# A change to a kernel

A Trainium2 kernel in Tile for eight cores. Each change is traced through the code before it is run; then its result is given, and at the end why.

## The inputs

From the reference program:

~~~python
D_MODEL = 1024
BATCH = 1
SEQ = 512
DEPTH = 1
GLA_HEADS = 4
GLA_DK = 128
GLA_DV = 128
GLA_RANK = 16
GLA_TAU = 16.0
GLA_CHUNK = 64
CONV_CH = D_MODEL // 2
CONV_K = 3
SWA_Q_HEADS = 8
SWA_KV_HEADS = 2
SWA_HEAD_DIM = 64
SWA_WINDOW = 128
D_FF = 2816
FFN_CONV_K = 3
N_BRANCH = 3
EPS = 1e-6
MIX_SIZES = (
    GLA_HEADS * GLA_DK,
    GLA_HEADS * GLA_DK,
    GLA_HEADS * GLA_DV,
    GLA_HEADS * GLA_DV,
    GLA_RANK,
    CONV_CH,
    CONV_CH,
    CONV_CH,
    SWA_Q_HEADS * SWA_HEAD_DIM,
    SWA_KV_HEADS * SWA_HEAD_DIM,
    SWA_KV_HEADS * SWA_HEAD_DIM,
    N_BRANCH * D_MODEL,
)
D_IN_TOTAL = sum(MIX_SIZES)
kernel_name = 'hybrid_gla_shortconv_swa_sink_block'
_drawn_inputs = setup_float32
def setup_float32(seed: int = 0) -> dict:
    key = jax.random.key(0)
    ks = jax.random.split(key, 17)
    f32 = jnp.float32
    def nrm(k, shape, scale):
        return jax.random.normal(k, shape, f32) * scale
    return {
        'x': nrm(ks[0], (BATCH, SEQ, D_MODEL), 1.0),
        'g_mix': 1.0 + nrm(ks[1], (DEPTH, D_MODEL), 0.02),
        'w_in': nrm(ks[2], (DEPTH, D_MODEL, D_IN_TOTAL), D_MODEL ** -0.5),
        'gla_w_alpha': nrm(ks[3], (DEPTH, GLA_RANK, GLA_HEADS * GLA_DK), GLA_RANK ** -0.5),
        'gla_b_alpha': nrm(ks[4], (DEPTH, GLA_HEADS * GLA_DK), 0.02),
        'gla_norm_g': 1.0 + nrm(ks[5], (DEPTH, GLA_HEADS * GLA_DV), 0.02),
        'conv_w': nrm(ks[6], (DEPTH, CONV_K, CONV_CH), CONV_K ** -0.5),
        'swa_sinks': nrm(ks[7], (DEPTH, SWA_Q_HEADS), 0.5),
        'w_gla_o': nrm(ks[8], (DEPTH, GLA_HEADS * GLA_DV, D_MODEL), (GLA_HEADS * GLA_DV) ** -0.5),
        'w_conv_o': nrm(ks[9], (DEPTH, CONV_CH, D_MODEL), CONV_CH ** -0.5),
        'w_swa_o': nrm(ks[10], (DEPTH, SWA_Q_HEADS * SWA_HEAD_DIM, D_MODEL), (SWA_Q_HEADS * SWA_HEAD_DIM) ** -0.5),
        'w_o': nrm(ks[11], (DEPTH, D_MODEL, D_MODEL), D_MODEL ** -0.5),
        'g_ffn': 1.0 + nrm(ks[12], (DEPTH, D_MODEL), 0.02),
        'w_up': nrm(ks[13], (DEPTH, D_MODEL, 2 * D_FF), D_MODEL ** -0.5),
        'ffn_conv_w': nrm(ks[14], (DEPTH, FFN_CONV_K, 2 * D_FF), FFN_CONV_K ** -0.5),
        'w_down': nrm(ks[15], (DEPTH, D_FF, D_MODEL), D_FF ** -0.5),
        'g_final': 1.0 + nrm(ks[16], (D_MODEL,), 0.02),
    }
def setup_float32(seed=0):
    import zlib
    import numpy as np
    out = dict(_drawn_inputs(seed))
    spreads = {}
    factors = {'gla_b_alpha': 8.0,
     'gla_norm_g': 8.0,
     'swa_sinks': 34.157,
     'g_ffn': 4.452,
     'g_final': 8.157}
    for name, (base, spread) in spreads.items():
        noise = np.random.default_rng([zlib.crc32(name.encode()), seed]).standard_normal(out[name].shape)
        drawn = base * np.exp(spread * noise) if base else spread * noise
        out[name] = __import__('jax').numpy.asarray(drawn.astype(out[name].dtype))
    for name, factor in factors.items():
        out[name] = (out[name] * factor).astype(out[name].dtype)
    return out
def setup_inputs():
    return {k: jnp.asarray(v).astype(jnp.bfloat16) for k, v in setup_float32(0).items()}
~~~

## The kernel

This version passes the check below. Parts that the changes do not touch are left out, as marked.

~~~python
import concourse.bass as bass
from concourse import mybir
from concourse.masks import make_identity
from concourse.kernels.custom_comms.mesh import (
    tile_mesh_allgather_device,
    tile_mesh_alltoall_device,
)
BF = mybir.dt.bfloat16
F32 = mybir.dt.float32
U8 = mybir.dt.uint8
A = mybir.AluOpType
F = mybir.ActivationFunctionType
X = mybir.AxisListType.X
G8 = [list(range(8))]
ALL = ("core_a", "core_b", "hbm")
EPS = 1e-6
OFF = dict(gq=0, gk=512, gv=1024, gr=1536, ga=2048, cx=2064, cb=2576, cc=3088,
           sq=3600, sk=4112, sv=4240, gt=4368)
def input_shard_spec():
    return {
        "w_gla_o": (None, None, ALL),
        "w_conv_o": (None, None, ALL),
        "w_swa_o": (None, None, ALL),
        "w_o": (None, None, ALL),
        "w_down": (None, ALL, None),
        "g_ffn": (None, ALL),
    }
def kernel(tc, ins, outs):
    nc = tc.nc
    V, S, P, T, D = nc.vector, nc.scalar, nc.gpsimd, nc.tensor, nc.sync
# ... lines 31 to 41 left out
    with tc.sbuf_pool(name="sb", bufs=1) as sb, tc.psum_pool(name="ps", bufs=1) as pp:
        def psum(name, bank, dt=F32):
            return pp.tile([128, 512 if dt == F32 else 1024], dt, name=name, tag=f"b{bank}", bufs=1)
        zi = [0]
        def zbank():
            zi[0] += 1
            return zi[0] % 2
        S.preload_act_table_set("natural_log_exp_and_others")
        grow = sb.tile([1, 1024], BF, name="grow")
        D.dma_start(grow[:], ins["g_mix"][0:1, :])
        xb = [sb.tile([128, 1024], BF, name=f"xb{b}", tag="xb", bufs=4) for b in range(4)]
        for b in range(4):
            D.dma_start(xb[b][:], x[b * 128:(b + 1) * 128, :])
        def load_w(name, off):
            t = sb.tile([128, 8, 128], BF, name="w_" + name)
            D.dma_start(t[:], w_in[:, :, bass.ds(off, 128)])
            return t
        row1 = sb.tile([1, 130], BF, name="row1")
        row5 = sb.tile([5, 128], BF, name="row5")
        frow = sb.tile([3, 2, 352], BF, name="frow")
        gfrow = sb.tile([1, 128], BF, name="gfrow")
        wskga = sb.tile([128, 8, 80], BF, name="wskga")
        D.dma_start(wskga[:, :, 0:64], w_in[:, :, bass.ds((j_d // 2) * 64 + OFF["sk"], 64)])
        D.dma_start(wskga[:, :, 64:80], w_in[:, :, OFF["ga"]:OFF["ga"] + 16])
        walpha = sb.tile([128, 128], BF, name="walpha")
# ... lines 67 to 73 left out
        wv = sb.tile([128, 8, 192], BF, name="wv")
# ... lines 75 to 80 left out
        wcc = load_w("cc", j_d * 128 + OFF["cc"])
        for i in range(2):
            D.dma_start(frow[:, i, :], ins["ffn_conv_w"][0][:, bass.ds(pd * 352 + i * 2816, 352)])
        wcb = load_w("cb", j_d * 128 + OFF["cb"])
        D.dma_start(gfrow[:], ins["g_final"][bass.ds(pd * 128, 128)].unsqueeze(0))
        wgt = [load_w(f"gt{i}", pd * 128 + (OFF["gt"] + 1024 * i)) for i in (2, 0, 1)]
        wbo = []
        for i, n in enumerate(("w_swa_o", "w_gla_o", "w_conv_o")):
            t = sb.tile([128, 4, 128], BF, name="t" + n)
            D.dma_start(t[:], ins[n][0].rearrange("(k p) n -> p k n", p=128))
            wbo.append(t)
        wo = sb.tile([128, 8, 128], BF, name="wo")
        D.dma_start(wo[:], ins["w_o"][0].rearrange("(k p) n -> p k n", p=128))
        wup = [sb.tile([128, 8, 352], BF, name=f"wup{i}") for i in range(2)]
        w_up = ins["w_up"][0].rearrange("(k p) n -> p k n", p=128)
        wdn = sb.tile([128, 3, 1024], BF, name="wdn")
        ones = sb.tile([128, 128], BF, name="ones")
        V.memset(ones[:], 1.0)
        eps = sb.tile([128, 1], F32, name="eps")
        P.memset(eps[:], EPS)
        ident = sb.tile([128, 128], BF, name="ident")
        make_identity(nc, ident[:])
        wz = sb.tile([128, 512], BF, name="wz")
        V.memset(wz[:], 0.0)
        identf = sb.tile([128, 128], F32, name="identf")
        make_identity(nc, identf[:])
        onesf = sb.tile([128, 128], F32, name="onesf")
        P.memset(onesf[:], 1.0)
        onec = sb.tile([128, 1], F32, name="onec")
        P.memset(onec[:], 1.0)
        tab = sb.tile([128, 8, 4], F32, name="tab")
        for c in range(8):
# ... lines 113 to 115 left out
            P.memset(tab[:, c, 2:3], float(c % 2))
            P.memset(tab[:, c, 3:4], -1e30 if c % 2 == 0 else 0.0)
        cst = sb.tile([128, 4], F32, name="cst")
        P.tensor_copy(cst[:], tab[:, bass.ds(pp_, 1), :].rearrange("p a b -> p (a b)"))
        def warm(n, bank=None):
            pw = psum("p_w", zbank() if bank is None else bank)
            for _ in range(n):
                T.matmul(pw[:], ident[:], wz[:], start=True, stop=True)
        gbc = sb.tile([128, 1024], BF, name="gbc")
        uT = sb.tile([128, 8, 514], BF, name="uT", tag="bB")
        P.memset(uT[:, :, 0:2], 0.0)
        ss = sb.tile([128, 4], F32, name="ss")
        rs = sb.tile([128, 4], F32, name="rs")
        sqj = sb.tile([128, 1024], BF, name="sqj")
        xg = [sb.tile([128, 1024], BF, name="xg", bufs=4) for _ in range(4)]
        tps = [psum("tp", 2 + b, BF) for b in range(4)]
        def rstd(b):
            S.activation(rs[:, b:b + 1], ss[:, b:b + 1], F.Ln, bias=eps[:], scale=1.0 / 1024)
            S.activation(rs[:, b:b + 1], rs[:, b:b + 1], F.Exp, scale=-0.5)
        def sq_a(b):
            S.activation(sqj[:], xb[b][:], F.Square, accum_out=ss[:, b:b + 1])
            rstd(b)
        def xgm(b):
            V.tensor_tensor(xg[b][:], xb[b][:], gbc[:], A.mult)
        def xgs(b):
            V.tensor_scalar(xg[b][:], xg[b][:], rs[:, b:b + 1], None, A.mult)
        def tpose(b):
            for k in range(8):
                T.transpose(tps[b][:, k * 128:(k + 1) * 128], xg[b][:, k * 128:(k + 1) * 128], ident[:])
        p_xs = psum("p_xs", 6, BF)
        xT = sb.tile([128, 512], F32, name="xT", tag="f2", bufs=7)
        def xtp(b):
            T.transpose(p_xs[:, b * 128:(b + 1) * 128], xb[b][:, bass.ds(pt * 128, 128)], ident[:])
        def cp(b, half):
            dst = uT[:, 4 * half:4 * half + 4, 2 + 128 * b:130 + 128 * b]
            src = tps[b][:, half * 512:half * 512 + 512].rearrange("p (k t) -> p k t", k=4)
            if half:
                S.activation(dst, src, F.Copy)
            else:
                V.tensor_copy(dst, src)
        def cp_v(b, half):
            V.tensor_copy(uT[:, 4 * half:4 * half + 4, 2 + 128 * b:130 + 128 * b],
                          tps[b][:, half * 512:half * 512 + 512].rearrange("p (k t) -> p k t", k=4))
        E = mybir.EngineType
        dist = sb.tile([128, 256], F32, name="dist")
        P.iota(dist[:], pattern=[[-1, 256]], base=128, channel_multiplier=1, allow_small_or_imprecise_dtypes=True)
        P.affine_select(out=dist[:], in_=dist[:], pattern=[[-1, 256]], compare_op=A.is_ge, fill=1e32, base=128, channel_multiplier=1)
        P.affine_select(out=dist[:], in_=dist[:], pattern=[[1, 256]], compare_op=A.is_ge, fill=1e32, base=-1, channel_multiplier=-1)
        bias = [sb.tile([128, 2, 256], F32, name=f"bias{i}") for i in range(2)]
# ... lines 165 to 168 left out
        amf = sb.tile([128, 128], BF, name="amf")
        P.memset(amf[:], 1.0)
        P.affine_select(out=amf[:], in_=amf[:], pattern=[[1, 128]], compare_op=A.is_ge, fill=0.0, base=0, channel_multiplier=-1)
        P.affine_select(out=amf[:, 64:128], in_=amf[:, 64:128], pattern=[[0, 64]], compare_op=A.is_ge, fill=0.0, base=-64, channel_multiplier=1)
        am = sb.tile([128, 2, 128], U8, name="am")
        P.tensor_copy(am[:, 0], amf[:])
        P.tensor_copy(am[:, 1], amf[:])
        NC = (128, 128, 96)
        def proj(w, rhs, m, n, name, bank):
            ps = psum(name, bank)
            for k in range(8):
                T.matmul(ps[0:m, 0:n], w[:, k, 0:m], rhs(k), start=(k == 0), stop=(k == 7))
            return ps
        r_all = lambda k: uT[:, k, 2:514]
        r_own = lambda k: uT[:, k, bass.ds(par_t * 256 + 2, 256)]
        r_cv = lambda k: uT[:, k, bass.ds(par_t * 256, 258)]
        sc1 = sb.tile([128, 3], F32, name="sc1")
        b_al, sink = sc1[:, 0:1], sc1[:, 1:3]
        sc5 = sb.tile([128, 5], F32, name="sc5")
        g_gla, cw, g_f = sc5[:, 0:1], sc5[:, 1:4], sc5[:, 4:5]
        fcw = sb.tile([128, 2, 3, 3], F32, name="fcw")
        gfin = sb.tile([128, 128], BF, name="gfin")
        gaT = sb.tile([128, 512], BF, name="gaT")
        skT = sb.tile([64, 640], BF, name="skT")
        sqT = [sb.tile([64, 256], BF, name=f"sqT{h}") for h in range(2)]
        lab = sb.tile([128, 512], F32, name="lab", tag="f2", bufs=7)
        lam = sb.tile([128, 512], F32, name="lam", tag="f2", bufs=7)
        cum = sb.tile([128, 8, 64], F32, name="cum", tag="f2", bufs=7)
        dev = sb.tile([128, 4, 64], F32, name="dev")
        E1, E2, E3 = (sb.tile([128, 256], F32, name=f"E{i}") for i in (1, 2, 3))
        b16 = sb.tile([128, 1], F32, name="b16")
        al = sb.tile([128, 4], F32, name="al")
        ke = sb.tile([128, 2, 256], BF, name="ke")
        qe = sb.tile([128, 256], BF, name="qe")
        mx, nm, den, es, rd = (sb.tile([128, 2, 2], F32, name=n) for n in ("mx", "nm", "den", "es", "rd"))
        vs = sb.tile([128, 5, 192], BF, name="vs")
        vsw = sb.tile([128, 3, 64], BF, name="vsw")
        kpT = sb.tile([128, 2, 128], BF, name="kpT")
        koT = [sb.tile([128, 2, 128], BF, name=f"koT{i}") for i in range(2)]
        at = sb.tile([128, 2, 128], BF, name="at")
        Tn = sb.tile([128, 4, 128], BF, name="Tn")
# ... lines 210 to 219 left out
        def gather(nm_, src):
            g = sb.tile([128, 8, 256], BF, name="g_" + nm_)
            tile_mesh_allgather_device(tc, g[:], src[:], "R p f -> S p R f", replica_groups=G8, stream=nm_)
            gath[nm_] = g
        lgs = [sb.tile([128, 2, 256], F32, name=f"lg{h}", tag="f2", bufs=7) for h in range(2)]
        prs = [sb.tile([128, 2, 256], BF, name=f"pr{h}") for h in range(2)]
        p_ss = {}
        def s_mm(h):
            p_ss[h] = psum("p_s", 6 + h)
            for i in range(2):
                T.matmul(p_ss[h][:, i * 256:(i + 1) * 256], sqT[h][:, i * 128:(i + 1) * 128],
                         skT[:, bass.ds(par_t * 256 + i * 128, 256)], start=True, stop=True)
        def s_lg(h, i):
            V.tensor_tensor_reduce(lgs[h][:, i], p_ss[h][:, i * 256:(i + 1) * 256], bias[h][:, i], 1.0, sink[:, h:h + 1],
                                   A.add, A.max, accum_out=mx[:, h, i:i + 1])
        def s_nm(h):
            V.tensor_scalar(nm[:, h, :], mx[:, h, :], -1.0, None, A.mult)
        def s_exp(h):
            S.activation(es[:, h, :], nm[:, h, :], F.Exp, bias=sink[:, h:h + 1])
            for i in range(2):
                S.activation(prs[h][:, i], lgs[h][:, i], F.Exp, bias=nm[:, h, i:i + 1], accum_out=den[:, h, i:i + 1])
        def s_den(h):
            V.tensor_tensor(den[:, h, :], den[:, h, :], es[:, h, :], A.add)
        def s_rd(h):
            V.reciprocal(rd[:, h, :], den[:, h, :])
        def s_sc(h, i):
            V.tensor_scalar(prs[h][:, i], prs[h][:, i], rd[:, h, i:i + 1], None, A.mult)
        def pt_mm(h):
            p_pt = psum("p_pt", 6 + h, BF)
            for i in range(2):
                for kb in range(2):
                    c0 = (i * 2 + kb) * 128
                    T.transpose(p_pt[:, c0:c0 + 128], prs[h][:, i, kb * 128:(kb + 1) * 128], ident[:])
            pT = sb.tile([128, 512], BF, name="pT", bufs=2)
            S.activation(pT[:], p_pt[:, 0:512], F.Copy)
            return pT
        def so_mm(h, pT):
            for i in range(2):
                for kb in range(2):
                    c0 = (i * 2 + kb) * 128
                    T.matmul(p_so[64 * h:64 * h + 64, i * 128:(i + 1) * 128], vsw[:, i + kb, :],
                             pT[:, c0:c0 + 128], start=(kb == 0), stop=(kb == 1))
        def v_mm(b, p_v):
            o = (b % 2) * 192
            for k in range(8):
                T.matmul(p_v[:, o:o + 192], uT[:, k, 2 + 128 * b:130 + 128 * b], wv[:, k, :], start=(k == 0), stop=(k == 7))
        def v_cp(b, p_v):
            S.activation(vs[:, 1 + b:3 + b, :], p_v[:, 0:384].rearrange("p (b d) -> p b d", b=2), F.Copy)
        v_own = lambda i: vs[:, bass.ds(par_t * 2 + (1 + i), 1), 0:128].rearrange("p a d -> p (a d)")
        def kt_mm(h):
            for b in (2 * h, 2 * h + 1):
                T.transpose(p_kt[:, b * 128:(b + 1) * 128], ke[:, b // 2, (b % 2) * 128:(b % 2) * 128 + 128], ident[:])
        def U_step(n):
            V.scalar_tensor_tensor(U[:, n + 1, :], U[:, n, :], al[:, n:n + 1], p_kv[:, 128 * n:128 * n + 128], A.mult, A.add)
        wg = {2: wgt[0], 0: wgt[1], 1: wgt[2]}
        NM = ("gl", "cv", "sw")
        th = {}
        def gates(hf):
            for n_, i in enumerate((2, 0, 1)):
                pg = proj(wg[i], lambda k: uT[:, k, 2 + hf * 256:258 + hf * 256], 128, 256, "p_g", (0, 6, 1)[n_])
                th[i, hf] = sb.tile([128, 256], BF, name=f"th{i}{hf}")
                S.activation(th[i, hf][:], pg[:, 0:256], F.Tanh, scale=0.5)
        h = sb.tile([128, 512], F32, name="h", tag="f2", bufs=7)
        ht = sb.tile([128, 4, 128], F32, name="ht", tag="f2", bufs=7)
        rb = sb.tile([128, 512], F32, name="rb", tag="f2", bufs=7)
        aT = sb.tile([128, 3, 512], BF, name="aT")
        es_ = [sb.tile([128, 2, 514], BF, name=f"e{c}") for c in range(3)]
# ... lines 287 to 289 left out
        def mix_y(hf, ii):
            for i in ii:
                for k in range(4):
                    T.matmul(pys[i][:, hf * 256:hf * 256 + 256], wbo[(1, 2, 0)[i]][:, k, :], gath[NM[i]][:, 2 * k + hf, :],
                             start=(k == 0), stop=(k == 3))
        def mix(hf):
            mg = None
            for n_, i in enumerate((2, 0, 1)):
                py = pys[i][:, hf * 256:hf * 256 + 256]
                m = sb.tile([128, 256], F32, name=f"mg{i}", bufs=2)
# ... lines 300 to 302 left out
                else:
                    mo = sb.tile([128, 256], F32 if n_ == 1 else BF, name=f"mgs{n_}", bufs=2)
                    V.tensor_tensor(mo[:], mg[:], m[:], A.add)
                    mg = mo
            mgs.append(mg)
            gm = sb.tile([128, 8, 256], BF, name=f"gm{hf}")
            tile_mesh_allgather_device(tc, gm[:], mg[:], "R p f -> S p R f", replica_groups=G8, stream=f"h{hf}")
            return gm
        def resid_mm(hf, gm):
            p_h = psum("p_h", 2)
            for k in range(8):
                T.matmul(p_h[:, 0:256], wo[:, k, :], gm[:, k, :], start=(k == 0), stop=(k == 7))
            c0 = slice(hf * 256, hf * 256 + 256)
            hp = sb.tile([128, 256], BF, name="hp", bufs=2)
            hsq = sb.tile([128, 256], BF, name="hsq", bufs=2)
            V.scalar_tensor_tensor(h[:, c0], p_h[:, 0:256], 0.5, xT[:, c0], A.mult, A.add)
            S.activation(hsq[:], h[:, c0], F.Square)
            V.tensor_scalar(hp[:], h[:, c0], g_f, None, A.mult)
            gh = sb.tile([128, 8, 256], BF, name=f"gh{hf}", tag=f"gh{hf}")
            tile_mesh_allgather_device(tc, gh[:], hp[:], "R p f -> S p R f", replica_groups=G8, stream=f"h{hf}")
            return hp, hsq, gh
        def resid_send(hf, hsq):
            p_hs = psum("p_hs", 5)
            for b in range(2):
                T.matmul(p_hs[:, b:b + 1], hsq[:, b * 128:(b + 1) * 128], ones[:, 0:1], start=True, stop=True)
            hl = sb.tile([128, 4], BF, name="hl", bufs=2)
            V.tensor_copy(hl[:, 0:2], p_hs[:, 0:2])
            V.tensor_tensor(hl[:, 2:4], p_hs[:, 0:2], hl[:, 0:2], A.subtract)
            gs = sb.tile([128, 8, 4], BF, name=f"gs{hf}")
            tile_mesh_allgather_device(tc, gs[:], hl[:], "R p f -> S p R f", replica_groups=G8, stream=f"s{hf}")
            return gs
        def htok(hf):
            p_ht = psum("p_ht", 5)
            for b in range(2):
                T.transpose(p_ht[:, b * 128:(b + 1) * 128], h[:, hf * 256 + b * 128:hf * 256 + (b + 1) * 128], identf[:])
            S.activation(ht[:, 2 * hf:2 * hf + 2, :].rearrange("p b d -> p (b d)"), p_ht[:, 0:256], F.Copy)
        def rsum(dst, g):
            V.reduce_sum(dst, g.rearrange("p r (c b) -> p b r c", c=2), axis=mybir.AxisListType.XY)
            S.activation(dst, dst, F.Ln, bias=eps[:], scale=1.0 / 1024)
            S.activation(dst, dst, F.Exp, scale=-0.5)
        def norm_a(hf, gh):
            hs = sb.tile([128, 2], F32, name="hs", bufs=2)
            rsum(hs[:], gh[:])
            dg = sb.tile([128, 2, 128], F32, name="dg", bufs=2)
            for b in range(2):
                V.tensor_scalar(dg[:, b], identf[:], hs[:, b:b + 1], None, A.mult)
            return dg
        def norm_b(hf, dg):
            p_rb = psum("p_rb", 5)
            T.matmul(p_rb[:, 0:256], onesf[:], dg[:].rearrange("p b t -> p (b t)"), start=True, stop=True)
            V.tensor_copy(rb[:, hf * 256:hf * 256 + 256], p_rb[:, 0:256])
        pus, tas, cvs, tgs = {}, {}, {}, {}
        def up_mm(hf, c, gh, i):
            n = NC[c]
            if i == 0:
                pus[hf, c] = psum("p_u", (0, 1, 6, 7, 3, 4)[3 * hf + c])
            pu = pus[hf, c]
            for k in range(8):
                T.matmul(pu[0:n, i * 256:i * 256 + 256], wup[i][:, k, c * 128:c * 128 + n], gh[:, k, 0:256], start=(k == 0), stop=(k == 7))
        def up_e(hf, c):
            t0, t1, n = hf * 256, hf * 256 + 256, NC[c]
            V.tensor_tensor(es_[c][0:n, :, 2 + t0:2 + t1], pus[hf, c][0:n, :].rearrange("p (i t) -> p i t", i=2),
                            rb[0:n, t0:t1].unsqueeze(1).broadcast_to([n, 2, 256]), A.mult)
        def up_tap(hf, c, i):
            t0, t1, n = hf * 256, hf * 256 + 256, NC[c]
            e = es_[c][:, i]
            ta = tas[hf, c, i] = sb.tile([128, 256], BF, name="ta", bufs=4)
            S.activation(ta[0:n, :], e[0:n, 1 + t0:1 + t1], F.Copy, scale=fcw[0:n, i, c, 1:2])
            tb = sb.tile([128, 256], BF, name="tb", bufs=4)
            if i and (hf or c):
                P.tensor_scalar(tb[0:n, :], e[0:n, t0:t1], fcw[0:n, i, c, 0:1], None, A.mult)
            else:
                S.activation(tb[0:n, :], e[0:n, t0:t1], F.Copy, scale=fcw[0:n, i, c, 0:1])
            P.tensor_tensor(ta[0:n, :], ta[0:n, :], tb[0:n, :], A.add)
        def up_ei(hf, c, i):
            t0, t1, n = hf * 256, hf * 256 + 256, NC[c]
            V.tensor_tensor(es_[c][0:n, i, 2 + t0:2 + t1], pus[hf, c][0:n, i * 256:i * 256 + 256], rb[0:n, t0:t1], A.mult)
        def up_tap_v(hf, c, i):
            t0, t1, n = hf * 256, hf * 256 + 256, NC[c]
            e = es_[c][:, i]
            ta = tas[hf, c, i] = sb.tile([128, 256], BF, name="ta", bufs=4)
            V.tensor_scalar(ta[0:n, :], e[0:n, t0:t1], fcw[0:n, i, c, 0:1], None, A.mult)
            V.scalar_tensor_tensor(ta[0:n, :], e[0:n, 1 + t0:1 + t1], fcw[0:n, i, c, 1:2], ta[0:n, :], A.mult, A.add)
        def up_cv(hf, c, i):
            t0, t1, n = hf * 256, hf * 256 + 256, NC[c]
            o = cvs[hf, c, i] = sb.tile([128, 256], BF, name=f"cvo{i}", bufs=4)
            V.scalar_tensor_tensor(o[0:n, :], es_[c][0:n, i, 2 + t0:2 + t1], fcw[0:n, i, c, 2:3], tas[hf, c, i][0:n, :], A.mult, A.add)
        def up_silu(hf, c):
            n = NC[c]
            tg = tgs[hf, c] = sb.tile([128, 256], BF, name="tg", bufs=3)
            S.activation(tg[0:n, :], cvs[hf, c, 0][0:n, :], F.Silu)
        def up_out(hf, c):
            t0, t1, n = hf * 256, hf * 256 + 256, NC[c]
            V.tensor_tensor(aT[0:n, c, t0:t1], tgs[hf, c][0:n, :], cvs[hf, c, 1][0:n, :], A.mult)
        pdns = {}
        def dn_mm(u, b, engines):
            for q in range(2):
                pdn = pdns[b, q] = psum("p_dn", ((2, 0), (1, 6), (2, 0), (1, 6))[b][q])
                for c in range(3):
                    n = NC[c]
                    T.matmul(pdn[:], aT[0:n, c, b * 128:b * 128 + 128], wdn[0:n, c, q * 512:(q + 1) * 512], start=(c == 0), stop=(c == 2))
                if engines is not None:
                    dn_cp(u, b, q, engines[q])
        def dn_cp(u, b, q, eng):
            src = pdns[b, q][:].rearrange("p (s d) -> p s d", s=4)
            dst = part_of[u][:, 4 * q:4 * q + 4, b - units[u][0], :]
            if eng is V:
                V.tensor_copy(dst, src)
            else:
                S.activation(dst, src, F.Copy)
        def dn_send(u):
            rq = sb.tile([128, 8, 128 * len(units[u])], BF, name=f"rq{u}")
            tile_mesh_alltoall_device(tc, rq[:], part_of[u].rearrange("p s b d -> p s (b d)"), replica_groups=G8, stream=f"t{u}")
            return rq
        def final_send(u, blocks, rq):
            nb, b0 = len(blocks), blocks[0]
            n = 128 * nb
            p_r = psum("p_r", (7, 3, 4)[u])
            for r in range(8):
                T.matmul(p_r[:, 0:n], ident[:], rq[:, r, :], start=(r == 0), stop=(r == 7))
            h2 = sb.tile([128, nb, 128], F32, name=f"h2{u}")
            V.tensor_tensor(h2[:], p_r[:, 0:n].rearrange("p (b d) -> p b d", b=nb), ht[:, b0:b0 + nb, :], A.add)
            fp = sb.tile([128, n + 2 * nb], BF, name=f"fp{u}")
            fs = sb.tile([128, nb], F32, name=f"fs{u}")
            fj = sb.tile([128, 128], BF, name="fj")
            for b in range(nb):
                S.activation(fj[:], h2[:, b], F.Square, accum_out=fs[:, b:b + 1])
            V.tensor_tensor(fp[:, 0:n].rearrange("p (b d) -> p b d", b=nb), h2[:], gfin[:].unsqueeze(1).broadcast_to([128, nb, 128]), A.mult)
            V.tensor_copy(fp[:, n:n + nb], fs[:])
            V.tensor_tensor(fp[:, n + nb:n + 2 * nb], fs[:], fp[:, n:n + nb], A.subtract)
            gz = sb.tile([128, 8, n + 2 * nb], BF, name=f"gz{u}", tag=("gh0", "gh1", "gz2")[u])
            tile_mesh_allgather_device(tc, gz[:], fp[:], "R p f -> S p R f", replica_groups=G8, stream=f"t{u}")
            return gz
        def final_out(u, blocks, gz):
            nb = len(blocks)
            fr = sb.tile([128, nb], F32, name=f"fr{u}")
            rsum(fr[:], gz[:, :, 128 * nb:130 * nb])
            for i, b in enumerate(blocks):
                ot = sb.tile([128, 1024], BF, name="ot", tag="xb", bufs=4)
                V.tensor_scalar(ot[:].rearrange("p (r d) -> p r d", r=8), gz[:, :, i * 128:(i + 1) * 128], fr[:, i:i + 1], None, A.mult)
                D.dma_start(out[b * 128:(b + 1) * 128, :], ot[:])
        parts = sb.tile([128, 2, 8, 2, 128], BF, name="parts", tag="bB")
        flat = parts[:].rearrange("p h s b d -> p (h s b d)")
        units = [(0, 1), (2,), (3,)]
        part_of = [flat[:, 0:2048].rearrange("p (s b d) -> p s b d", s=8, b=2),
                   flat[:, 2048:3072].rearrange("p (s b d) -> p s b d", s=8, b=1),
                   flat[:, 3072:4096].rearrange("p (s b d) -> p s b d", s=8, b=1)]
        with tc.manual_schedule(engines={E.PE, E.Activation, E.DVE}):
            pgb = [psum("p_gb", (7, 0)[i]) for i in range(2)]
            for i in range(2):
                T.matmul(pgb[i][:], ones[0:1, :], grow[:, i * 512:(i + 1) * 512], start=True, stop=True)
            S.activation(gbc[:, 0:512], pgb[0][:], F.Copy)
            V.tensor_copy(gbc[:, 512:1024], pgb[1][:])
            warm(6)
            xgm(0)
            sq_a(0)
            xgm(1)
            xgs(0)
            sq_a(1)
            tpose(0)
            xtp(0)
            warm(3)
            xgm(2)
            cp(0, 0)
            cp_v(0, 1)
            xgs(1)
            sq_a(2)
            tpose(1)
            xtp(1)
            warm(3)
            xgm(3)
            cp(1, 0)
            cp_v(1, 1)
            xgs(2)
            tpose(2)
            xtp(2)
            warm(3)
            sq_a(3)
            cp(2, 0)
            cp(2, 1)
            xgs(3)
            tpose(3)
            xtp(3)
            cp(3, 0)
            cp(3, 1)
            p_sk = proj(wskga, r_all, 80, 512, "p_sk", 0)
            p_c = psum("p_c", 7)
            T.matmul(p_c[:, 0:1], row1[0:1, 0:128], ones[0:1, 0:1], start=True, stop=True)
            T.matmul(p_c[:, 1:3], ones[0:1, :], row1[0:1, 128:130], start=True, stop=True)
            V.tensor_copy(xT[:], p_xs[:, 0:512])
            V.tensor_copy(sc1[:], p_c[:, 0:3])
            S.activation(gaT[64:80, :], p_sk[64:80, :], F.Copy)
            V.tensor_copy(skT[:, 128:640], p_sk[0:64, :])
            p_sq = proj(wsq, r_own, 128, 256, "p_sq", 1)
            for hh in range(2):
                S.activation(sqT[hh][:], p_sq[64 * hh:64 * hh + 64, 0:256], F.Copy, scale=0.125)
            p_la = psum("p_la", 2)
            T.matmul(p_la[:], walpha[64:80, :], gaT[64:80, :], start=True, stop=True)
            S.activation(lab[:], p_la[:], F.Abs, bias=b_al)
            V.tensor_scalar(lam[:], p_la[:], b_al, 0.0, A.add, A.min)
            S.activation(lab[:], lab[:], F.Exp, scale=-1.0)
            S.activation(lab[:], lab[:], F.Ln, bias=onec[:])
# ... lines 505 to 557 left out
            U = sb.tile([128, 4, 128], F32, name="U", tag="f2", bufs=7)
# ... lines 559 to 566 left out
            s_sc(1, 1)
            p_at = psum("p_at", 3)
            for i in range(2):
                T.matmul(p_at[:, i * 128:(i + 1) * 128], ke[:, 1, i * 128:(i + 1) * 128],
                         qe[:, i * 128:(i + 1) * 128], start=True, stop=True)
            V.copy_predicated(at[:], am[:], p_at[:, 0:256].rearrange("p (b i) -> p b i", b=2))
            p_gr = proj(wgr, r_own, 128, 256, "p_gr", 5)
            grc = sb.tile([128, 256], F32, name="grc")
            V.tensor_scalar(grc[:], p_gr[:, 0:256], -80.0, None, A.max)
            p_cx = proj(wcx, r_cv, 128, 258, "p_cx", 0)
            cxs = sb.tile([128, 258], BF, name="cxs")
            S.activation(cxs[:], p_cx[:, 0:258], F.Copy)
            pT1 = pt_mm(1)
            sgr = sb.tile([128, 256], F32, name="sgr")
            S.activation(sgr[:], grc[:], F.Exp, scale=-1.0)
            S.activation(sgr[:], sgr[:], F.Ln, bias=onec[:])
            S.activation(sgr[:], sgr[:], F.Exp, scale=-1.0)
            P.tensor_tensor(sgr[:], sgr[:], grc[:], A.mult)
            p_so = psum("p_so", 3)
            so_mm(0, pT0)
            p_o = psum("p_o", 2)
            for i in range(2):
                T.matmul(p_o[:, i * 128:(i + 1) * 128], v_own(i), at[:, i, :], start=True, stop=False)
                for c in range(2):
                    s0 = i * 128 + c * 64
                    T.matmul(p_o[:, s0:s0 + 64], Tn[:, 2 * i + c, :], qe[:, s0:s0 + 64], start=False, stop=(c == 1))
            osq = sb.tile([128, 256], BF, name="osq")
            S.activation(osq[:], p_o[:, 0:256], F.Square)
            p_c2 = psum("p_c2", 6)
            T.matmul(p_c2[:, 0:5], row5[0:5, :], ident[0:5, 0:5], start=True, stop=True)
            for i in range(2):
                for c in range(3):
                    o = 8 + (i * 3 + c) * 3
                    T.matmul(p_c2[0:NC[c], o:o + 3], frow[0:3, i, c * 128:c * 128 + NC[c]], ident[0:3, 0:3], start=True, stop=True)
            T.matmul(p_c2[:, 128:256], ones[0:1, :], gfrow[0:1, :], start=True, stop=True)
            p_cc = proj(wcc, r_cv, 128, 258, "p_cc", 1)
            ca = sb.tile([128, 258], F32, name="ca")
            V.tensor_tensor(ca[:], p_cc[:, 0:258], cxs[:], A.mult)
            so_mm(1, pT1)
            o_sw = sb.tile([128, 256], BF, name="o_sw")
            S.activation(o_sw[:], p_so[:, 0:256], F.Copy)
            gather("sw", o_sw)
            V.tensor_copy(sc5[:], p_c2[:, 0:5])
            fc2 = lambda n, c0, c1: p_c2[0:n, 8:26].rearrange("p (i c k) -> p i c k", i=2, c=3)[:, :, c0:c1]
            V.tensor_copy(fcw[:, :, 0:2], fc2(128, 0, 2))
            V.tensor_copy(fcw[0:96, :, 2:3], fc2(96, 2, 3))
            V.tensor_copy(gfin[:], p_c2[:, 128:256])
            p_ms = psum("p_ms", 4)
            T.matmul(p_ms[:, 0:256], ones[:], osq[:], start=True, stop=True)
            og = sb.tile([128, 256], F32, name="og")
            V.scalar_tensor_tensor(og[:], p_o[:, 0:256], g_gla, sgr[:], A.mult, A.mult)
            orr = sb.tile([128, 256], F32, name="orr")
            S.activation(orr[:], p_ms[:, 0:256], F.Ln, bias=eps[:], scale=1.0 / 128)
            S.activation(orr[:], orr[:], F.Exp, scale=-0.5)
            o_gl = sb.tile([128, 256], BF, name="o_gl")
            V.tensor_tensor(o_gl[:], og[:], orr[:], A.mult)
            gather("gl", o_gl)
            p_cb = proj(wcb, r_own, 128, 256, "p_cb", 5)
            cy = sb.tile([128, 256], F32, name="cy")
            S.activation(cy[:], ca[:, 2:258], F.Copy, scale=cw[:, 2:3])
            S.preload_act_table_set("silu_and_others")
            V.scalar_tensor_tensor(cy[:], ca[:, 1:257], cw[:, 1:2], cy[:], A.mult, A.add)
            V.scalar_tensor_tensor(cy[:], ca[:, 0:256], cw[:, 0:1], cy[:], A.mult, A.add)
            o_cv = sb.tile([128, 256], BF, name="o_cv")
            V.tensor_tensor(o_cv[:], p_cb[:, 0:256], cy[:], A.mult)
            gather("cv", o_cv)
            V.tensor_copy(wup[0][0:1, 0, 0:1], o_cv[0:1, 0:1])
            D.dma_start(wup[0][:], w_up[:, :, bass.ds(pd * 352, 352)])
            gates(0)
            pys = {2: psum("p_y", 7), 0: psum("p_y", 4), 1: psum("p_y", 3)}
            mix_y(0, (2, 0, 1))
            gm0 = mix(0)
            V.tensor_copy(wup[1][0:1, 0, 0:1], mgs[0][0:1, 0:1])
            D.dma_start(wup[1][:], w_up[:, :, bass.ds(pd * 352 + 2816, 352)])
            gates(1)
            S.preload_act_table_set("natural_log_exp_and_others")
            hq = resid_mm(0, gm0)
            mix_y(1, (2, 0))
            gh0, gs0 = hq[2], resid_send(0, hq[1])
            mix_y(1, (1,))
            gm1 = mix(1)
            htok(0)
            up_mm(0, 0, gh0, 0)
            dg = norm_a(0, gs0)
            up_mm(0, 0, gh0, 1)
            norm_b(0, dg)
            up_e(0, 0)
            up_tap(0, 0, 0)
            hq = resid_mm(1, gm1)
            up_tap(0, 0, 1)
            up_mm(0, 1, gh0, 0)
            gh1, gs1 = hq[2], resid_send(1, hq[1])
            V.tensor_copy(wdn[0:1, :, 0:1], hq[0][0:1, 0:3].unsqueeze(2))
            D.dma_start(wdn[:, 0:2, :], ins["w_down"][0][0:256, :].rearrange("(k p) n -> p k n", p=128))
            D.dma_start(wdn[0:96, 2, :], ins["w_down"][0][256:352, :])
            up_mm(0, 1, gh0, 1)
            up_cv(0, 0, 0)
            htok(1)
# ... lines 665 to 667 left out
            for i in range(2):
                up_mm(0, 2, gh0, i)
            dg = norm_a(1, gs1)
            S.preload_act_table_set("silu_and_others")
            up_cv(0, 1, 0)
            up_silu(0, 0)
            up_tap(0, 1, 1)
            up_e(0, 2)
            norm_b(1, dg)
            up_out(0, 0)
            up_silu(0, 1)
            for i in range(2):
                up_mm(1, 0, gh1, i)
            up_tap(0, 2, 0)
            up_tap(0, 2, 1)
            up_cv(0, 1, 1)
            up_out(0, 1)
            up_e(1, 0)
            up_tap(1, 0, 0)
# ... lines 687 to 689 left out
            up_tap(1, 0, 1)
            up_out(0, 2)
            for i in range(2):
                up_mm(1, 1, gh1, i)
            up_e(1, 1)
            up_cv(1, 0, 0)
            up_cv(1, 0, 1)
            up_tap(1, 1, 0)
            up_silu(1, 0)
            up_tap(1, 1, 1)
            up_out(1, 0)
            dn_mm(0, 0, None)
            up_mm(1, 2, gh1, 0)
            dn_cp(0, 0, 0, S)
            up_cv(1, 1, 0)
            up_cv(1, 1, 1)
            up_silu(1, 1)
            up_ei(1, 2, 0)
            up_mm(1, 2, gh1, 1)
            up_tap(1, 2, 0)
            dn_cp(0, 0, 1, V)
            up_out(1, 1)
            up_ei(1, 2, 1)
            up_tap_v(1, 2, 1)
            up_cv(1, 2, 0)
            up_silu(1, 2)
            up_cv(1, 2, 1)
            up_out(1, 2)
            dn_mm(0, 1, (S, V))
            rq0 = dn_send(0)
            S.preload_act_table_set("natural_log_exp_and_others")
            dn_mm(1, 2, (V, S))
            rq1 = dn_send(1)
            dn_mm(2, 3, (V, S))
            rq2 = dn_send(2)
            gz0 = final_send(0, units[0], rq0)
            gz1 = final_send(1, units[1], rq1)
            gz2 = final_send(2, units[2], rq2)
            final_out(0, units[0], gz0)
            final_out(1, units[1], gz1)
            final_out(2, units[2], gz2)
~~~

## The check

Each version is built for the chip and then run in the instruction-level simulator with its race detector on. The run must end, and the outputs must be finite and agree with the reference within bounds. A version can fail by a data race, a semaphore race, a deadlock, NaN or inf, wrong values, a read of memory that it has not written, or a refusal by the build. The simulator fills memory that was never written with NaN and refuses most reads of bytes that still belong to an earlier tile. Tile gives a tile its slot at its first write; tiles of one tag take their slots in the order in which the code first writes them, while other ready work may be reordered; a deadlock over slots is found when the kernel is built.

## Change 1, to the kernel above

~~~diff
--- before.py
+++ after.py
@@ -98,6 +98,8 @@
         V.memset(ones[:], 1.0)
         eps = sb.tile([128, 1], F32, name="eps")
         P.memset(eps[:], EPS)
+        mhalf = sb.tile([128, 2], F32, name="mhalf")
+        P.memset(mhalf[:], -0.5)
         ident = sb.tile([128, 128], BF, name="ident")
         make_identity(nc, ident[:])
         wz = sb.tile([128, 512], BF, name="wz")
@@ -129,12 +131,11 @@
         sqj = sb.tile([128, 1024], BF, name="sqj")
         xg = [sb.tile([128, 1024], BF, name="xg", bufs=4) for _ in range(4)]
         tps = [psum("tp", 2 + b, BF) for b in range(4)]
+        def sq_a(b):
+            S.activation(sqj[:], xb[b][:], F.Square, scale=1.0 / 32, accum_out=ss[:, b:b + 1])
         def rstd(b):
-            S.activation(rs[:, b:b + 1], ss[:, b:b + 1], F.Ln, bias=eps[:], scale=1.0 / 1024)
-            S.activation(rs[:, b:b + 1], rs[:, b:b + 1], F.Exp, scale=-0.5)
-        def sq_a(b):
-            S.activation(sqj[:], xb[b][:], F.Square, accum_out=ss[:, b:b + 1])
-            rstd(b)
+            P.tensor_scalar(ss[:, b:b + 1], ss[:, b:b + 1], EPS, None, A.add)
+            P.tensor_tensor(rs[:, b:b + 1], ss[:, b:b + 1], mhalf[:, 0:1], A.pow)
         def xgm(b):
             V.tensor_tensor(xg[b][:], xb[b][:], gbc[:], A.mult)
         def xgs(b):
@@ -316,7 +317,7 @@
             hp = sb.tile([128, 256], BF, name="hp", bufs=2)
             hsq = sb.tile([128, 256], BF, name="hsq", bufs=2)
             V.scalar_tensor_tensor(h[:, c0], p_h[:, 0:256], 0.5, xT[:, c0], A.mult, A.add)
-            S.activation(hsq[:], h[:, c0], F.Square)
+            S.activation(hsq[:], h[:, c0], F.Square, scale=1.0 / 32)
             V.tensor_scalar(hp[:], h[:, c0], g_f, None, A.mult)
             gh = sb.tile([128, 8, 256], BF, name=f"gh{hf}", tag=f"gh{hf}")
             tile_mesh_allgather_device(tc, gh[:], hp[:], "R p f -> S p R f", replica_groups=G8, stream=f"h{hf}")
@@ -325,10 +326,9 @@
             p_hs = psum("p_hs", 5)
             for b in range(2):
                 T.matmul(p_hs[:, b:b + 1], hsq[:, b * 128:(b + 1) * 128], ones[:, 0:1], start=True, stop=True)
-            hl = sb.tile([128, 4], BF, name="hl", bufs=2)
-            V.tensor_copy(hl[:, 0:2], p_hs[:, 0:2])
-            V.tensor_tensor(hl[:, 2:4], p_hs[:, 0:2], hl[:, 0:2], A.subtract)
-            gs = sb.tile([128, 8, 4], BF, name=f"gs{hf}")
+            hl = sb.tile([128, 2], F32, name="hl", bufs=2)
+            V.tensor_scalar(hl[:], p_hs[:, 0:2], EPS / 8, None, A.add)
+            gs = sb.tile([128, 8, 2], F32, name=f"gs{hf}")
             tile_mesh_allgather_device(tc, gs[:], hl[:], "R p f -> S p R f", replica_groups=G8, stream=f"s{hf}")
             return gs
         def htok(hf):
@@ -337,9 +337,8 @@
                 T.transpose(p_ht[:, b * 128:(b + 1) * 128], h[:, hf * 256 + b * 128:hf * 256 + (b + 1) * 128], identf[:])
             S.activation(ht[:, 2 * hf:2 * hf + 2, :].rearrange("p b d -> p (b d)"), p_ht[:, 0:256], F.Copy)
         def rsum(dst, g):
-            V.reduce_sum(dst, g.rearrange("p r (c b) -> p b r c", c=2), axis=mybir.AxisListType.XY)
-            S.activation(dst, dst, F.Ln, bias=eps[:], scale=1.0 / 1024)
-            S.activation(dst, dst, F.Exp, scale=-0.5)
+            V.reduce_sum(dst, g.rearrange("p r b -> p b r"), axis=X)
+            P.tensor_tensor(dst, dst, mhalf[:, 0:dst.shape[-1]], A.pow)
         def norm_a(hf, gh):
             hs = sb.tile([128, 2], F32, name="hs", bufs=2)
             rsum(hs[:], gh[:])
@@ -356,9 +355,11 @@
             n = NC[c]
             if i == 0:
                 pus[hf, c] = psum("p_u", (0, 1, 6, 7, 3, 4)[3 * hf + c])
-            pu = pus[hf, c]
+            if (hf, c, i) == (1, 2, 1):
+                pus["last"] = psum("p_u", 5)
+            pu, o = (pus["last"], 0) if (hf, c, i) == (1, 2, 1) else (pus[hf, c], i * 256)
             for k in range(8):
-                T.matmul(pu[0:n, i * 256:i * 256 + 256], wup[i][:, k, c * 128:c * 128 + n], gh[:, k, 0:256], start=(k == 0), stop=(k == 7))
+                T.matmul(pu[0:n, o:o + 256], wup[i][:, k, c * 128:c * 128 + n], gh[:, k, 0:256], start=(k == 0), stop=(k == 7))
         def up_e(hf, c):
             t0, t1, n = hf * 256, hf * 256 + 256, NC[c]
             V.tensor_tensor(es_[c][0:n, :, 2 + t0:2 + t1], pus[hf, c][0:n, :].rearrange("p (i t) -> p i t", i=2),
@@ -376,7 +377,7 @@
             P.tensor_tensor(ta[0:n, :], ta[0:n, :], tb[0:n, :], A.add)
         def up_ei(hf, c, i):
             t0, t1, n = hf * 256, hf * 256 + 256, NC[c]
-            V.tensor_tensor(es_[c][0:n, i, 2 + t0:2 + t1], pus[hf, c][0:n, i * 256:i * 256 + 256], rb[0:n, t0:t1], A.mult)
+            V.tensor_tensor(es_[c][0:n, i, 2 + t0:2 + t1], (pus["last"] if i else pus[hf, c])[0:n, 0:256], rb[0:n, t0:t1], A.mult)
         def up_tap_v(hf, c, i):
             t0, t1, n = hf * 256, hf * 256 + 256, NC[c]
             e = es_[c][:, i]
@@ -422,24 +423,23 @@
                 T.matmul(p_r[:, 0:n], ident[:], rq[:, r, :], start=(r == 0), stop=(r == 7))
             h2 = sb.tile([128, nb, 128], F32, name=f"h2{u}")
             V.tensor_tensor(h2[:], p_r[:, 0:n].rearrange("p (b d) -> p b d", b=nb), ht[:, b0:b0 + nb, :], A.add)
-            fp = sb.tile([128, n + 2 * nb], BF, name=f"fp{u}")
-            fs = sb.tile([128, nb], F32, name=f"fs{u}")
+            fp = sb.tile([128, n // 2 + nb], F32, name=f"fp{u}")
+            fs = fp[:, n // 2:n // 2 + nb]
             fj = sb.tile([128, 128], BF, name="fj")
             for b in range(nb):
-                S.activation(fj[:], h2[:, b], F.Square, accum_out=fs[:, b:b + 1])
-            V.tensor_tensor(fp[:, 0:n].rearrange("p (b d) -> p b d", b=nb), h2[:], gfin[:].unsqueeze(1).broadcast_to([128, nb, 128]), A.mult)
-            V.tensor_copy(fp[:, n:n + nb], fs[:])
-            V.tensor_tensor(fp[:, n + nb:n + 2 * nb], fs[:], fp[:, n:n + nb], A.subtract)
-            gz = sb.tile([128, 8, n + 2 * nb], BF, name=f"gz{u}", tag=("gh0", "gh1", "gz2")[u])
+                S.activation(fj[:], h2[:, b], F.Square, scale=1.0 / 32, accum_out=fs[:, b:b + 1])
+            V.tensor_tensor(fp[:, 0:n // 2].bitcast(BF).rearrange("p (b d) -> p b d", b=nb), h2[:], gfin[:].unsqueeze(1).broadcast_to([128, nb, 128]), A.mult)
+            V.tensor_scalar(fs, fs, EPS / 8, None, A.add)
+            gz = sb.tile([128, 8, n // 2 + nb], F32, name=f"gz{u}", tag=("gh0", "gh1", "gz2")[u])
             tile_mesh_allgather_device(tc, gz[:], fp[:], "R p f -> S p R f", replica_groups=G8, stream=f"t{u}")
             return gz
         def final_out(u, blocks, gz):
             nb = len(blocks)
             fr = sb.tile([128, nb], F32, name=f"fr{u}")
-            rsum(fr[:], gz[:, :, 128 * nb:130 * nb])
+            rsum(fr[:], gz[:, :, 64 * nb:65 * nb])
             for i, b in enumerate(blocks):
                 ot = sb.tile([128, 1024], BF, name="ot", tag="xb", bufs=4)
-                V.tensor_scalar(ot[:].rearrange("p (r d) -> p r d", r=8), gz[:, :, i * 128:(i + 1) * 128], fr[:, i:i + 1], None, A.mult)
+                V.tensor_scalar(ot[:].rearrange("p (r d) -> p r d", r=8), gz[:, :, i * 64:(i + 1) * 64].bitcast(BF), fr[:, i:i + 1], None, A.mult)
                 D.dma_start(out[b * 128:(b + 1) * 128, :], ot[:])
         parts = sb.tile([128, 2, 8, 2, 128], BF, name="parts", tag="bB")
         flat = parts[:].rearrange("p h s b d -> p (h s b d)")
@@ -451,38 +451,41 @@
             pgb = [psum("p_gb", (7, 0)[i]) for i in range(2)]
             for i in range(2):
                 T.matmul(pgb[i][:], ones[0:1, :], grow[:, i * 512:(i + 1) * 512], start=True, stop=True)
-            S.activation(gbc[:, 0:512], pgb[0][:], F.Copy)
-            V.tensor_copy(gbc[:, 512:1024], pgb[1][:])
-            warm(6)
+            for i in range(2):
+                V.tensor_copy(gbc[:, i * 512:i * 512 + 512], pgb[i][:])
+            for b in range(4):
+                sq_a(b)
+            warm(5)
             xgm(0)
-            sq_a(0)
+            rstd(0)
             xgm(1)
             xgs(0)
-            sq_a(1)
+            rstd(1)
+            xgm(3)
             tpose(0)
             xtp(0)
-            warm(3)
-            xgm(2)
-            cp(0, 0)
-            cp_v(0, 1)
+            warm(2)
             xgs(1)
-            sq_a(2)
             tpose(1)
             xtp(1)
-            warm(3)
-            xgm(3)
+            warm(2)
+            cp(0, 0)
+            xgm(2)
+            rstd(2)
             cp(1, 0)
-            cp_v(1, 1)
             xgs(2)
             tpose(2)
             xtp(2)
-            warm(3)
-            sq_a(3)
+            warm(2)
+            cp(0, 1)
+            rstd(3)
+            xgs(3)
+            cp(1, 1)
+            tpose(3)
+            xtp(3)
+            warm(1)
             cp(2, 0)
             cp(2, 1)
-            xgs(3)
-            tpose(3)
-            xtp(3)
             cp(3, 0)
             cp(3, 1)
             p_sk = proj(wskga, r_all, 80, 512, "p_sk", 0)
@@ -582,8 +585,6 @@
             S.activation(sgr[:], sgr[:], F.Ln, bias=onec[:])
             S.activation(sgr[:], sgr[:], F.Exp, scale=-1.0)
             P.tensor_tensor(sgr[:], sgr[:], grc[:], A.mult)
-            p_so = psum("p_so", 3)
-            so_mm(0, pT0)
             p_o = psum("p_o", 2)
             for i in range(2):
                 T.matmul(p_o[:, i * 128:(i + 1) * 128], v_own(i), at[:, i, :], start=True, stop=False)
@@ -592,6 +593,12 @@
                     T.matmul(p_o[:, s0:s0 + 64], Tn[:, 2 * i + c, :], qe[:, s0:s0 + 64], start=False, stop=(c == 1))
             osq = sb.tile([128, 256], BF, name="osq")
             S.activation(osq[:], p_o[:, 0:256], F.Square)
+            p_so = psum("p_so", 3)
+            so_mm(0, pT0)
+            so_mm(1, pT1)
+            o_sw = sb.tile([128, 256], BF, name="o_sw")
+            S.activation(o_sw[:], p_so[:, 0:256], F.Copy)
+            gather("sw", o_sw)
             p_c2 = psum("p_c2", 6)
             T.matmul(p_c2[:, 0:5], row5[0:5, :], ident[0:5, 0:5], start=True, stop=True)
             for i in range(2):
@@ -599,20 +606,9 @@
                     o = 8 + (i * 3 + c) * 3
                     T.matmul(p_c2[0:NC[c], o:o + 3], frow[0:3, i, c * 128:c * 128 + NC[c]], ident[0:3, 0:3], start=True, stop=True)
             T.matmul(p_c2[:, 128:256], ones[0:1, :], gfrow[0:1, :], start=True, stop=True)
-            p_cc = proj(wcc, r_cv, 128, 258, "p_cc", 1)
-            ca = sb.tile([128, 258], F32, name="ca")
-            V.tensor_tensor(ca[:], p_cc[:, 0:258], cxs[:], A.mult)
-            so_mm(1, pT1)
-            o_sw = sb.tile([128, 256], BF, name="o_sw")
-            S.activation(o_sw[:], p_so[:, 0:256], F.Copy)
-            gather("sw", o_sw)
-            V.tensor_copy(sc5[:], p_c2[:, 0:5])
-            fc2 = lambda n, c0, c1: p_c2[0:n, 8:26].rearrange("p (i c k) -> p i c k", i=2, c=3)[:, :, c0:c1]
-            V.tensor_copy(fcw[:, :, 0:2], fc2(128, 0, 2))
-            V.tensor_copy(fcw[0:96, :, 2:3], fc2(96, 2, 3))
-            V.tensor_copy(gfin[:], p_c2[:, 128:256])
             p_ms = psum("p_ms", 4)
             T.matmul(p_ms[:, 0:256], ones[:], osq[:], start=True, stop=True)
+            V.tensor_copy(sc5[:], p_c2[:, 0:5])
             og = sb.tile([128, 256], F32, name="og")
             V.scalar_tensor_tensor(og[:], p_o[:, 0:256], g_gla, sgr[:], A.mult, A.mult)
             orr = sb.tile([128, 256], F32, name="orr")
@@ -621,6 +617,13 @@
             o_gl = sb.tile([128, 256], BF, name="o_gl")
             V.tensor_tensor(o_gl[:], og[:], orr[:], A.mult)
             gather("gl", o_gl)
+            fc2 = lambda n, c0, c1: p_c2[0:n, 8:26].rearrange("p (i c k) -> p i c k", i=2, c=3)[:, :, c0:c1]
+            V.tensor_copy(fcw[:, :, 0:2], fc2(128, 0, 2))
+            V.tensor_copy(fcw[0:96, :, 2:3], fc2(96, 2, 3))
+            V.tensor_copy(gfin[:], p_c2[:, 128:256])
+            p_cc = proj(wcc, r_cv, 128, 258, "p_cc", 1)
+            ca = sb.tile([128, 258], F32, name="ca")
+            V.tensor_tensor(ca[:], p_cc[:, 0:258], cxs[:], A.mult)
             p_cb = proj(wcb, r_own, 128, 256, "p_cb", 5)
             cy = sb.tile([128, 256], F32, name="cy")
             S.activation(cy[:], ca[:, 2:258], F.Copy, scale=cw[:, 2:3])
@@ -639,7 +642,6 @@
             V.tensor_copy(wup[1][0:1, 0, 0:1], mgs[0][0:1, 0:1])
             D.dma_start(wup[1][:], w_up[:, :, bass.ds(pd * 352 + 2816, 352)])
             gates(1)
-            S.preload_act_table_set("natural_log_exp_and_others")
             hq = resid_mm(0, gm0)
             mix_y(1, (2, 0))
             gh0, gs0 = hq[2], resid_send(0, hq[1])
@@ -668,7 +670,6 @@
             for i in range(2):
                 up_mm(0, 2, gh0, i)
             dg = norm_a(1, gs1)
-            S.preload_act_table_set("silu_and_others")
             up_cv(0, 1, 0)
             up_silu(0, 0)
             up_tap(0, 1, 1)
@@ -698,33 +699,30 @@
             up_silu(1, 0)
             up_tap(1, 1, 1)
             up_out(1, 0)
-            dn_mm(0, 0, None)
             up_mm(1, 2, gh1, 0)
-            dn_cp(0, 0, 0, S)
+            up_mm(1, 2, gh1, 1)
             up_cv(1, 1, 0)
+            up_ei(1, 2, 0)
             up_cv(1, 1, 1)
             up_silu(1, 1)
-            up_ei(1, 2, 0)
-            up_mm(1, 2, gh1, 1)
             up_tap(1, 2, 0)
-            dn_cp(0, 0, 1, V)
-            up_out(1, 1)
             up_ei(1, 2, 1)
             up_tap_v(1, 2, 1)
+            up_out(1, 1)
+            dn_mm(0, 0, (S, S))
             up_cv(1, 2, 0)
             up_silu(1, 2)
             up_cv(1, 2, 1)
             up_out(1, 2)
             dn_mm(0, 1, (S, V))
             rq0 = dn_send(0)
-            S.preload_act_table_set("natural_log_exp_and_others")
             dn_mm(1, 2, (V, S))
             rq1 = dn_send(1)
+            gz0 = final_send(0, units[0], rq0)
             dn_mm(2, 3, (V, S))
             rq2 = dn_send(2)
-            gz0 = final_send(0, units[0], rq0)
             gz1 = final_send(1, units[1], rq1)
+            final_out(0, units[0], gz0)
             gz2 = final_send(2, units[2], rq2)
-            final_out(0, units[0], gz0)
             final_out(1, units[1], gz1)
             final_out(2, units[2], gz2)
~~~

### Trace

1. Hunks in order.
 - `mhalf` [128,2] F32, memset to -0.5 on GpSimd.
 - `sq_a` scales by 1/32; `rstd` moves from ScalarE Ln/Exp to GpSimd add and pow on `ss`, `rs`.
 - `hsq` scaled by 1/32.
 - `hl`/`gs` become F32, two columns instead of four BF.
 - `rsum`: reduce over r, then pow on GpSimd.
 - `up_mm`/`up_ei`: case (1,2,1) goes to a new tile `pus["last"]` in bank 5.
 - `final_send`/`final_out`: `fp`, `gz` become F32 with bitcast BF payload; tags gh0, gh1, gz2 kept.
 - Prologue reordered: `warm` called five times instead of four, `cp_v` no longer called.
 - `p_so`, `so_mm` and the `sw` gather move after `osq`; `p_cc`/`ca` and the `fcw`/`gfin` copies move after the `gl` gather.
 - Three `preload_act_table_set` calls removed.
 - Tail: `up_mm(1,2,1)` goes ahead of `dn_mm(0,0)`, whose copies are both ScalarE; `final_send(0)` goes before `dn_mm(2,3)`; `final_out(0)` before `final_send(2)`.

2. First normalisation. Square with scale 1/32 gives x²/1024, so `ss` is the mean square. GpSimd adds EPS in place, then `rs = ss ** -0.5`. Old: exp(-0.5·ln(ss/1024+EPS)), the same. All operands are SBUF F32 [128,1] or [128,2], so the rule that GpSimd has no PSUM access is not touched. `mhalf` is memset before any use. Is a stale read possible between the two Pool instructions? The GPSIMD page of the Trainium skill warns about reading partitions another core wrote; here each core reads its own 16 partitions, and Tile tracks the dependency anyway. Pow as a GpSimd `tensor_tensor` operator: the Trainium skill does not say; it stays a residual risk.

3. Prologue order. ScalarE: four `sq_a`, then `cp(0,1)`, `cp(1,1)`, `cp(2,1)`, `cp(3,1)`. VectorE: both gbc copies, xgm(0), xgm(1), xgs(0), xgm(3), xgs(1), cp(0,0), xgm(2), cp(1,0), xgs(2), xgs(3), cp(2,0), cp(3,0). PE: tpose 0,1,2,3. Is any xgs before its xgm or rstd? xgs(0) follows xgm(0) and rstd(0); xgs(1) follows rstd(1); xgs(2) follows xgm(2), rstd(2); xgs(3) follows xgm(3), rstd(3). tpose(b) follows xgs(b) in each case, and cp(b,·) follows tpose(b). `xg` first writes are 0,1,3,2 over four slots, so none waits. Every quarter of `uT` is still copied: halves 0 and 1 for b=0..3.

4. Same-bank reads by two engines: cp(b,0) on VectorE and cp(b,1) on ScalarE read bank 2+b. The PSUM page of the Trainium skill names read/read collisions, but both reads go through one tile, and Tile serialises same-bank accesses of two engines in a tensor. Closed.

5. `warm` banks: zi runs 1,2,3,4,5, giving banks 1,0,1,0,1. `p_gb` in bank 0 is read by VectorE before the second call can write. Next come `p_sk` bank 0 and `p_sq` bank 1; p_w is never read. The parity after the prologue flips, 4 to 5 calls. Could a later `warm` without a bank land on a live tile? Any such call would be in left-out lines 505–557 and so on; no printed later line calls `zbank`. Not decidable, not counted.

6. Second normalisation. `hsq` = h²/1024 in BF; matmul against ones sums 128 channels; `hl` adds EPS/8; over eight ranks the sum is mean + EPS. `gs` [128,8,2]: "p r b -> p b r" reduced on X gives [128,2], matching `hs`. Bytes per rank: 2·4 = 8, formerly 4·2 = 8. `mhalf[:, 0:2]` fits. Dropping the hi/lo split loses nothing, since F32 travels.

7. Final normalisation. u=0: nb=2, n=256, `fp` is 128+2=130 F32. Payload `fp[:, 0:128].bitcast(BF)` is 256 BF; `fs` is columns 128:130. `rsum(gz[:, :, 128:130])`: 64·2 to 65·2, right. u=1: n=128, `fp` 65 wide, sums in 64:65, right. Payload block i: columns 64i to 64i+64, 128 BF each, shape [128,8,128], matching ot "(r d)". Does the bitcast of a strided slice hold? The last dimension is step 1 and rows are 520 or 260 bytes, whole 4-byte words, so a rescaled row step is exact. Sums: `accum_out` fills fs before the VectorE add of EPS/8. `fs` and payload occupy disjoint columns, all written before the gather. gz0 is 8·130·4 = 4160 bytes, as before with 8·260·2.

8. Reuse of gh0, gh1 by gz0, gz1. gh0's last read is up_mm(0,2,·); gh1's is up_mm(1,2,1). A peer's gz1 send follows its receipt of this core's rq1, which follows up_out(1,2) here and so all gh1 reads. Ordered by data.

9. Bank 5 for `pus["last"]`. Earlier bank 5 users end with norm_b(1), whose `rb` copy precedes up_e(1,0). up_mm(1,2,1) writes columns 0:256 with o=0; up_ei(1,2,1) reads 0:256 of `last`. up_ei(1,2,0) reads bank 4 columns 0:256, written by up_mm(1,2,0). No column unwritten is read, and PE writing bank 5 no longer meets a read of bank 4.

10. Tail slots. `ta` (4): the (1,2,1) tile takes the slot of (1,0,1), read by up_cv(1,0,1) earlier. `cvo` (4): (1,2) takes (0,1)'s slot, whose silu and up_out are earlier. `tg` (3): (1,2) takes (0,2)'s, read by up_out(0,2). ScalarE: silu(1,1), taps, dn copies, silu(1,2); VectorE's up_out(1,1) needs only silu(1,1). dn_mm(0,0) needs aT columns 0:128, from up_out(0,0..2), all earlier. Banks 2 and 0: p_h and pus[0,0] are consumed. No cycle.

11. Cross-core order. final_send(0) on PE waits rq0; every core issues dn_send(0) and dn_send(1) before it. final_out(0) waits gz0; every core's final_send(0) precedes it. dn_send(2) waits nothing from final_out. Stream t0 still sees all-to-all then allgather; t1 and t2 likewise. p_r banks 7, 3, 4 held pus[1,0], [1,1], [1,2], all read earlier.

12. Attention move. `p_so` in bank 3 follows copy_predicated's read of `p_at`; pT0, pT1 fill the two `pT` slots and both are read after. `sc5` is copied before `og` uses `g_gla`; `cw` before cy; `fcw`, `gfin` before the FFN. gates banks 0, 6, 1 come after readers of p_cx, p_c2, p_cc. `so_mm` groups are each completed before the next `start`, so clearing bits harms nothing.

13. Removed table preloads. After the kept silu preload no printed line uses Ln or Exp: rsum no longer does. Remaining are Tanh, Copy, Square, Silu. The ScalarE page of the Trainium skill says a compiler pass places loads where needed, so a miss costs time only. `orr` and `sgr` precede the preload.

14. Weighing. No certain fault was found. The riskiest new accesses are the GpSimd pow and the F32 `gz` viewed as BF; the latter is closed by `gz[:, :, i * 64:(i + 1) * 64].bitcast(BF)` agreeing with `fp[:, 0:n // 2].bitcast(BF)`. Residual risk is a builder refusal of pow and the parity flip in left-out lines. The forecast is a pass.

Verdict before the run: it passes the check (chance of passing: 82 in 100).

### Result

The version passed the check.

## Why change 1 passed

A near version produced NaN or inf:

~~~text
concourse.bass_interp.WorkerFailure: Worker process crashed during simulation: 2 (exit code 1), 8 (exit code 1)
Worker 2 raised bass_rust.NonfiniteError: hl_826 has 2 nan elements, 0.390625%
(The other workers' errors are in this exception's `raised`, and on stderr.)
~~~

From that version to this one (the hunks that bear on the fault; 2 others are left out):

~~~diff
--- before.py
+++ after.py
@@ -327,7 +327,7 @@
             for b in range(2):
                 T.matmul(p_hs[:, b:b + 1], hsq[:, b * 128:(b + 1) * 128], ones[:, 0:1], start=True, stop=True)
-            hl = sb.tile([128, 4], BF, name="hl", bufs=2)
-            V.tensor_scalar(hl[:].bitcast(F32), p_hs[:, 0:2], EPS / 8, None, A.add)
-            gs = sb.tile([128, 8, 4], BF, name=f"gs{hf}")
+            hl = sb.tile([128, 2], F32, name="hl", bufs=2)
+            V.tensor_scalar(hl[:], p_hs[:, 0:2], EPS / 8, None, A.add)
+            gs = sb.tile([128, 8, 2], F32, name=f"gs{hf}")
             tile_mesh_allgather_device(tc, gs[:], hl[:], "R p f -> S p R f", replica_groups=G8, stream=f"s{hf}")
             return gs
@@ -424,12 +424,12 @@
             h2 = sb.tile([128, nb, 128], F32, name=f"h2{u}")
             V.tensor_tensor(h2[:], p_r[:, 0:n].rearrange("p (b d) -> p b d", b=nb), ht[:, b0:b0 + nb, :], A.add)
-            fp = sb.tile([128, n + 2 * nb], BF, name=f"fp{u}")
-            fs = fp[:, n:n + 2 * nb].bitcast(F32)
+            fp = sb.tile([128, n // 2 + nb], F32, name=f"fp{u}")
+            fs = fp[:, n // 2:n // 2 + nb]
             fj = sb.tile([128, 128], BF, name="fj")
             for b in range(nb):
                 S.activation(fj[:], h2[:, b], F.Square, scale=1.0 / 32, accum_out=fs[:, b:b + 1])
-            V.tensor_tensor(fp[:, 0:n].rearrange("p (b d) -> p b d", b=nb), h2[:], gfin[:].unsqueeze(1).broadcast_to([128, nb, 128]), A.mult)
+            V.tensor_tensor(fp[:, 0:n // 2].bitcast(BF).rearrange("p (b d) -> p b d", b=nb), h2[:], gfin[:].unsqueeze(1).broadcast_to([128, nb, 128]), A.mult)
             V.tensor_scalar(fs, fs, EPS / 8, None, A.add)
-            gz = sb.tile([128, 8, n + 2 * nb], BF, name=f"gz{u}", tag=("gh0", "gh1", "gz2")[u])
+            gz = sb.tile([128, 8, n // 2 + nb], F32, name=f"gz{u}", tag=("gh0", "gh1", "gz2")[u])
             tile_mesh_allgather_device(tc, gz[:], fp[:], "R p f -> S p R f", replica_groups=G8, stream=f"t{u}")
             return gz
~~~

It could most easily have broken in the dtype through which F32 sums are read. The passing version has `hl = sb.tile([128, 2], F32, name="hl", bufs=2)`, written by `V.tensor_scalar(hl[:], p_hs[:, 0:2], EPS / 8, None, A.add)`, so each stored word is a true finite sum.

The near version put the same bytes in `[128, 4]` BF through `hl[:].bitcast(F32)`. Seen as bf16, half the elements are low mantissa bits, some of which can have an all-ones exponent field. The message fits: 0.390625% of 128·4 = 512 elements is 2, and `hl_826` held 2 NaN. The sums need not be wrong. The rule, that values are tested for finiteness in the dtype through which they are seen, comes from the message. The failing instruction is not named; likely it is one that sees `hl` as BF, such as the gather.

`fp` now runs the other way: F32 storage carrying BF pairs through `fp[:, 0:n // 2].bitcast(BF)`. An F32 word takes its sign and exponent from one bf16 half, so it is non-finite only if that half is. Payload and sums are therefore both safe under F32. The near version's BF `fp` holding F32 sums had the same exposure; not run that far.

On a chip. No chip run of this version is shown, and a pass in the simulator leaves that open.

The trace in hindsight. Steps 6 and 7 decided it: the `gs` and `gz` shapes, the columns 128:130 and 64:65, and 4160 bytes for `gz0` all recount. They matched bytes and columns but never asked how a finiteness test reads the reinterpreted words, which is what the near version exposes. The pass settles the doubt over `A.pow` in a GpSimd `tensor_tensor` for the build and simulator only, and shows that the parity flip of `warm` broke nothing there. Step 5 left that flip open on left-out lines; step 10 relied on the left-out `up_cv` and `up_silu` of (0, 2) for its `cvo` and `tg` slots, while every `ta` tile from (1,0,1) to (1,2,1) is printed.

To carry over. When a change packs F32 values and bf16 data into one tile, check what each word means in the dtype of every view through which it is read: F32 bits seen as bf16 can look like NaN to the simulator, while finite bf16 pairs seen as F32 cannot.
